# A change to a kernel

A Trainium2 kernel in Tile. Each change is traced through the code before it is run; then its result is given, and at the end why.

## The inputs

From the reference program:

~~~python
D_MODEL = 1024
BATCH = 1
SEQ = 1024
DEPTH = 2
GRID_W = 64
CTX_LEN = 256
EPS = 1e-6
POOL_WINDOWS = (2, 4, 8, 16)
POOL_GROUPS = len(POOL_WINDOWS)
POOL_GROUP_DIM = D_MODEL // 8
POOL_WIDTH = POOL_GROUPS * POOL_GROUP_DIM
SGU_HEADS = 4
SGU_HEAD_DIM = D_MODEL // 8
SGU_WIDTH = SGU_HEADS * SGU_HEAD_DIM
CHUNK = 128
AB_IN = 2 * POOL_WIDTH + 3 * SGU_WIDTH
AB_MIX = POOL_WIDTH + SGU_WIDTH
FNET_HEADS = 4
FNET_HEAD_DIM = D_MODEL // 8
FNET_WIDTH = FNET_HEADS * FNET_HEAD_DIM
MLA_HEADS = 8
QK_NOPE = 64
QK_ROPE = 32
V_DIM = 64
Q_LORA = D_MODEL // 4
KV_LORA = D_MODEL // 8
MLA_WIDTH = MLA_HEADS * V_DIM
CD_IN = 2 * FNET_WIDTH + Q_LORA + KV_LORA + QK_ROPE + MLA_WIDTH
CD_MIX = FNET_WIDTH + MLA_WIDTH
ROPE_AXIS = QK_ROPE // 2
ROPE_BASE = 10000.0
Q_BLOCK = 128
ALPHA = (2 * DEPTH) ** 0.25
BETA = (8 * DEPTH) ** -0.25
N_EVEN = (DEPTH + 1) // 2
N_ODD = DEPTH // 2
kernel_name = "hybrid_pool_sgu_fnet_mla_diffusion_block"
~~~

## The kernel

This version passes the check below. Parts that the changes do not touch are left out, as marked.

~~~python
import math
from contextlib import ExitStack
import numpy as np
import concourse.bass as bass
import concourse.tile as tile
from concourse import mybir
from concourse.masks import make_identity
F32 = mybir.dt.float32
F32R = mybir.dt.float32r
AF = mybir.ActivationFunctionType
ALU = mybir.AluOpType
AX = mybir.AxisListType
PSUM = bass.MemoryType.PSUM
DRAM = bass.MemoryType.DRAM
P = 128
D = 1024
S = 1024
C = 256
T = S + C
NT = T // P
NL = S // P
KT = D // P
EPS = 1e-6
ALPHA = 4 ** 0.25
WINDOWS = (2, 4, 8, 16)
HEADS = 8
ROPE = 32
NOPE = 64
VD = 64
DK = NOPE + ROPE
SCALE = DK ** -0.5
GRID_W = 64
R_C, R_CC, R_PS, R_G0, R_B0, R_BM0, R_BM1, R_QN, R_KN, R_ALL = 0, 8, 16, 20, 28, 36, 60, 84, 86, 87
def _f(ap):
    return ap.bitcast(F32)
def hybrid_block(tc, A):
    nc = tc.nc
    ctx = ExitStack()
    with ctx:
        _body(nc, tc, A, ctx)
def _body(nc, tc, A, ctx):
    def pool(name, bufs=1, side=None, space=None, stack=ctx):
        kw = {}
        if side:
            kw["side"] = side
        if space is not None:
            kw["space"] = space
        return stack.enter_context(tc.tile_pool(name=name, bufs=bufs, **kw))
    psums, st_ps = [], [ExitStack()]
    psums.append(pool("psum", space=PSUM, stack=st_ps[0]))
    def next_psum(name):
        st_ps[0].close()
        st_ps[0] = ctx.enter_context(ExitStack())
        psums.append(pool(name, space=PSUM, stack=st_ps[0]))
    con = pool("con")
    TR = (0, 5, 3, 5)
    def ps_mm(name, shape=(P, 512)):
        return psums[-1].tile(list(shape), F32, tag="mm", name=name, bufs=3)
    def ps_tr(name, shape=(P, 512)):
        return psums[-1].tile(list(shape), F32, tag="tr", name=name, bufs=TR[len(psums)])
    wp = pool("wp", bufs=2)
    keep = pool("keep")
    dram = pool("dram", space=DRAM)
    xn_d = dram.tile([S, D], F32, name="xn_d")
    ident = con.tile([P, P], F32, name="ident")
    make_identity(nc, ident)
    cols = con.tile([P, R_ALL], F32, name="cols")
    gate1_d = dram.tile([1, D], F32, name="gate1_d")
    def slot(pl, k, shape, dt, name):
        return pl.tile(shape, dt, tag=f"s{k}", name=name)
    def split(dH, dL, src, h="v", l="p"):
        if h == "v":
            nc.vector.tensor_copy(dH, src)
        else:
            nc.scalar.copy(dH, src)
        if l == "p":
            nc.gpsimd.tensor_sub(dL, src, _f(dH))
        else:
            nc.vector.tensor_sub(dL, src, _f(dH))
    class Weights:
        def __init__(self):
            self.order, self.state = [], {}
        def add(self, name, src, nk, n, dst=None, eng=None):
            self.order.append(name)
            self.state[name] = dict(src=src, nk=nk, n=n, dst=dst, eng=eng, todo=None)
        def fetch(self, name, lag=0.0, step=3.0, dst=None):
            w = self.state[name]
            if w["todo"] is not None:
                return
            nk, n = w["nk"], w["n"]
            if dst is None:
                h = wp.tile([P, 2048], F32R, tag="wH", name="wH_" + name)
                l = wp.tile([P, 2048], F32R, tag="wL", name="wL_" + name)
            else:
                h, l = dst
            h = h[:, :nk * n].rearrange("p (k n) -> p k n", k=nk)
            l = l[:, :nk * n].rearrange("p (k n) -> p k n", k=nk)
            w["hl"], w["todo"] = (h, l), []
            per = max(1, min(nk, 1024 // n))
            eng = w["eng"] or ("v", "p")
            for i, k0 in enumerate(range(0, nk, per)):
                kk = min(per, nk - k0)
                def step_fn(i=i, k0=k0, kk=kk):
                    split(h[:, k0:k0 + kk, :], l[:, k0:k0 + kk, :], w["raw"][i], eng[0], eng[1])
                def dma_fn(i=i, k0=k0, kk=kk):
                    raw = wp.tile([P, 1024], F32, tag="raw", name=f"raw_{name}_{k0}", bufs=3)
                    rv = raw[:, :kk * n].rearrange("p (k n) -> p k n", k=kk)
                    nc.sync.dma_start(out=rv, in_=w["src"][:, k0:k0 + kk, :])
                    w.setdefault("raw", {})[i] = rv
                w["todo"].append([dma_fn, step_fn, 0])
            for i, it in enumerate(w["todo"]):
                if i < 2:
                    self._go(it, 1)
                defer(lag + i * step, lambda it=it, i=i: (self._go(it, 2), i + 2 < len(w["todo"]) and
                                                         self._go(w["todo"][i + 2], 1)))
        @staticmethod
        def _go(it, upto):
            while it[2] < upto:
                it[it[2]]()
                it[2] += 1
        def use(self, name, ahead=True, lag=4.0, step=3.0):
            self.fetch(name)
            for it in self.state[name]["todo"]:
                self._go(it, 2)
            i = self.order.index(name)
            if ahead and i + 1 < len(self.order):
                self.fetch(self.order[i + 1], lag, step)
            return self.state[name]["hl"]
    W = Weights()
    def w_cols(w, c0, n):
        return w[:, c0:c0 + n].rearrange("(k p) n -> p k n", p=P)
    clock = [0.0]
    queue = []
    busy = [False]
    def defer(dt, fn):
        queue.append((clock[0] + dt, fn))
        queue.sort(key=lambda q: q[0])
    def tick(upto=None):
        if busy[0]:
            return
        busy[0] = True
        while queue and queue[0][0] <= (clock[0] if upto is None else upto):
            queue.pop(0)[1]()
        busy[0] = False
    def flush():
        tick(1e18)
    def spread(fns, dt, lag=0.0):
        for i, fn in enumerate(fns):
            defer(lag + i * dt, fn)
    def mm3(out, terms):
        width = 1
        for d_ in out.shape[1:]:
            width *= d_
        n = 3 * len(terms)
        i = 0
        for aH, aL, bH, bL in terms:
            for a, b in ((aH, bH), (aH, bL), (aL, bH)):
                nc.tensor.matmul(out, lhsT=a, rhs=b, start=(i == 0), stop=(i == n - 1))
                i += 1
            clock[0] += 3 * max(0.107, width * 0.000422)
            if i < n:
                tick()
    def rsqrt(sp, v, n, name, bias=EPS):
        s = sp.tile([P, n], F32, tag="rs_s", name="rs_s" + name, bufs=2)
        e = sp.tile([P, n], F32, tag="rs_e", name="rs_e" + name, bufs=2)
        r = sp.tile([P, n], F32, tag="rs_r", name="rs_r" + name, bufs=2)
        t = sp.tile([P, n], F32, tag="rs_t", name="rs_t" + name, bufs=2)
        nc.vector.tensor_scalar(e, v, 1.0, bias, op0=ALU.mult, op1=ALU.add)
        nc.scalar.activation(s, e, AF.Sqrt)
        nc.vector.reciprocal(r, s)
        nc.vector.tensor_mul(t, r, r)
        nc.vector.tensor_mul(t, t, e)
# ... lines 173 to 177 left out
    rows = ld.tile([R_ALL, P], F32, name="rows")
# ... lines 179 to 186 left out
    ones = hp.tile([P, P], F32, name="ones")
    nc.gpsimd.memset(ones, 1.0)
    tb = hp.tile([P, 8], F32, name="tb")
    scv = hp.tile([P, 2, KT], F32, name="scv")
    mod0 = hp.tile([P, 16, 2], F32, name="mod0")
    mod1 = hp.tile([P, 16, 2], F32, name="mod1")
# ... lines 193 to 207 left out
    mrow = ld.tile([2, 2048], F32, name="mrow")
# ... lines 209 to 216 left out
    def build_block(xs, sc_of, sh_of, hl, name):
        def step(kp):
            pt = ps_tr(f"pt{name}_{kp}", (P, 2, 256))
            for kk in range(2):
                for i in range(2):
                    k = 2 * kp + kk
                    nc.tensor.transpose(pt[:, kk, i * P:(i + 1) * P], xs[i][:, k * P:(k + 1) * P], ident)
            clock[0] += 0.44
            h32 = hp.tile([P, 2, 256], F32, tag="h32", name=f"h32{name}_{kp}", bufs=2)
            for kk in range(2):
                k = 2 * kp + kk
                nc.scalar.activation(h32[:, kk, :], pt[:, kk, :], AF.Identity, bias=sh_of(k), scale=sc_of(k))
            split(hl[:, 0, 2 * kp:2 * kp + 2, :], hl[:, 1, 2 * kp:2 * kp + 2, :], h32, "v", "p" if kp % 2 else "v")
# ... lines 230 to 241 left out
        hl = slot(keep if b in (0, 1) else var, b, [P, 2, KT, 256], F32R, f"h0_{b}")
        cnd = 0 if b < 4 else 1
        steps.append(build_block(xs, lambda k, cnd=cnd: mod0[:, 8 + k, cnd:cnd + 1],
                                 lambda k, cnd=cnd: mod0[:, k, cnd:cnd + 1], hl, f"a{b}"))
# ... lines 246 to 253 left out
    Y = [s_.rearrange("p (t k c) -> p t k c", t=4, k=KT) for s_ in S567]
    spare = S567[2][:, 2048:4096]
    gate0 = spare.rearrange("p (a d) -> p a d", a=2)
    def y_of(seg, k):
        return Y[seg][:, 0:(4 if seg < 2 else 2), k, :]
    SEG = ((0, 512), (512, 512), (1024, 256))
    def t_group(wh, wl, hs, evac, segs=(0, 1, 2)):
        for sg in segs:
            n = SEG[sg][1]
            for j in range(2):
                ps = ps_mm("ps_mm")
                for bb in range(n // 256):
                    h = hs[2 * sg + bb]
                    mm3(ps[:, bb * 256:(bb + 1) * 256],
                        [(wh[:, k, j * P:(j + 1) * P], wl[:, k, j * P:(j + 1) * P], h[:, 0, k, :], h[:, 1, k, :])
                         for k in range(KT)])
                evac(sg, j, ps[:, :n])
                tick()
# ... lines 272 to 276 left out
    def aux(src, nk, n, h, l, name):
        raw = wp.tile([P, 1024], F32, tag="raw", name="raw_" + name, bufs=3)
        rv = raw[:, :nk * n].rearrange("p (k n) -> p k n", k=nk)
        nc.sync.dma_start(out=rv, in_=src)
        split(h, l, raw[:, :nk * n], "v", "p")
    def weighted(w, c0, cnds, acc, name, done):
        def step(k):
            raw = wp.tile([P, 1024], F32, tag="raw", name=f"rawm{name}{k}", bufs=3)
            nc.sync.dma_start(out=raw, in_=w[k * P:(k + 1) * P, c0:c0 + 1024])
            def add():
                for i, cn in enumerate(cnds):
                    s = scv[:, cn, k:k + 1]
                    for q in range(2):
# ... lines 290 to 295 left out
                        else:
                            tmp = hp.tile([P, 512], F32, tag="h32", name="tmp", bufs=2)
# ... lines 298 to 303 left out
    def gate_rows(b, cnds, dst, name):
        def done(acc):
            out = dst
            if out is None:
                out = wp.tile([P, 1024], F32, tag="raw", name="gate1", bufs=3).rearrange("p (a d) -> p a d", a=1)
            br = wp.tile([P, D], F32, tag="raw", name="br" + name, bufs=3)
# ... lines 310 to 320 left out
    def mod_cols(q):
        def done(acc):
            ps = ps_tr("ps_t1", (P, 8, 2))
            def one(i, j):
                nc.tensor.matmul(ps[:, j, i:i + 1], lhsT=acc(i, slice(j * P, (j + 1) * P)), rhs=ones[:, 0:1],
                                 start=True, stop=True)
                clock[0] += 0.21
            spread([lambda i=i, j=j: one(i, j) for i in range(2) for j in range(8)] + [lambda: mod_add(q, ps)], 1.4)
        return done
    def mod_add(q, ps):
        m = mod1[:, q * 8:(q + 1) * 8, :]
        for c2 in range(2):
            nc.vector.tensor_add(m[:, :, c2], ps[:, :, c2], cols[:, R_BM1 + 8 * q:R_BM1 + 8 * q + 8])
        if q == 1:
            fold()
    def fold():
        nc.vector.tensor_scalar(mod1[:, 8:16, :], mod1[:, 8:16, :], 1.0, 1.0, op0=ALU.mult, op1=ALU.add)
        for c2 in range(2):
            nc.vector.tensor_mul(tb, mod1[:, 8:16, c2], cols[:, R_B0:R_B0 + 8])
            nc.vector.tensor_add(mod1[:, 0:8, c2], mod1[:, 0:8, c2], tb)
            nc.vector.tensor_mul(mod1[:, 8:16, c2], mod1[:, 8:16, c2], cols[:, R_G0:R_G0 + 8])
    def acc_in(slab):
        def acc(i, c):
            h, o = c.start // 512, c.start % 512
            a0 = (2 * i + h) * D + 512 + o
            return slab[:, a0:a0 + c.stop - c.start]
        return acc
# ... lines 348 to 353 left out
    pwH = pp.tile([P, 4 * P], F32R, name="pwH")
    pwL = pp.tile([P, 4 * P], F32R, name="pwL")
    ec = pp.tile([P, 4, 32], F32, name="ec")
    nc.gpsimd.dma_start(out=ec, in_=A["edge"].partition_broadcast(P))
    PADW = 8 + S + 8 + C + 8
    OFF = (8, 8 + 512, 8 + S + 8)
    half_done = set()
    def pool_sums(g, a):
        cur, m = a, 0
        for lv in range(g + 1):
            nx = pp.tile([P, PADW], F32, tag="S", name=f"S{g}{lv}", bufs=2)
# ... lines 365 to 370 left out
        for q, e0 in enumerate((8, S, 8 + S + 8, 8 + S + C)):
            nc.gpsimd.tensor_mul(cur[:, e0:e0 + 8], cur[:, e0:e0 + 8], ec[:, g, q * 8:(q + 1) * 8])
        return cur
    def pool_diff(g, a, cur, sg):
        n, o = SEG[sg][1], OFF[sg]
        d32 = spare[:, PADW:PADW + 512]
        dH = pp.tile([P, 512], F32R, tag="dH", name="dH")
        dL = pp.tile([P, 512], F32R, tag="dL", name="dL")
        nc.vector.scalar_tensor_tensor(d32[:, :n], cur[:, o:o + n], 1.0 / WINDOWS[g], a[:, o:o + n],
                                       op0=ALU.mult, op1=ALU.subtract)
        split(dH[:, :n], dL[:, :n], d32[:, :n], "s", "v")
        defer(4.0, lambda: pool_mix(g, sg, dH, dL))
    def pool_mix(g, sg, dH, dL):
        n = SEG[sg][1]
        ps = ps_tr("ps_p")
        mm3(ps[:, :n], [(pwH[:, g * P:(g + 1) * P], pwL[:, g * P:(g + 1) * P], dH[:, :n], dL[:, :n])])
        y, pv, sc = y_of(sg, g), ps[:, :n].rearrange("p (t c) -> p t c", c=P), cols[:, R_PS + g:R_PS + g + 1]
        if (sg, g) in half_done:
            nc.vector.scalar_tensor_tensor(y, pv, sc, y, op0=ALU.mult, op1=ALU.mult)
        else:
            nc.scalar.activation(y, pv, AF.Copy, scale=sc)
        half_done.add((sg, g))
    def pool_group(g, a, lag, step):
        cur = pool_sums(g, a)
        spread([lambda sg=sg: pool_diff(g, a, cur, sg) for sg in range(3)], step, lag)
    for ch in (1, 0):
# ... lines 397 to 399 left out
        pads = [pp.tile([P, PADW], F32, tag="pad", name=f"pad{ch}"), spare[:, 0:PADW]]
        for pd in pads:
            for a0 in (0, 8 + S, PADW - 8):
                nc.gpsimd.memset(pd[:, a0:a0 + 8], 0.0)
        def ev_a(sg, j, ps, pads=pads):
            nc.scalar.copy(pads[j][:, OFF[sg]:OFF[sg] + SEG[sg][1]], ps)
        t_group(wh, wl, h0, ev_a)
# ... lines 407 to 409 left out
        def ev_ga(sg, j, ps, ch=ch):
            g = 2 * ch + j
            y, pv, n = y_of(sg, g), ps.rearrange("p (t c) -> p t c", c=P), SEG[sg][1]
            if (sg, g) in half_done:
                sl = hp.tile([P, 512], F32, tag="h32", name="slg", bufs=2)[:, :n]
                nc.scalar.activation(sl, ps, AF.Silu)
                nc.vector.tensor_mul(y, sl.rearrange("p (t c) -> p t c", c=P), y)
            else:
                nc.scalar.activation(y, pv, AF.Silu)
            half_done.add((sg, g))
# ... lines 420 to 424 left out
    wsH = sv.tile([P, 4 * P], F32R, name="wsH")
    wsL = sv.tile([P, 4 * P], F32R, name="wsL")
    bsb = sv.tile([P, 4, P], F32, name="bsb")
    aux(A["ab_sgu_wT"], 4, P, wsH, wsL, "ws")
    nc.gpsimd.dma_start(out=bsb, in_=A["ab_sgu_b"].partition_broadcast(P))
    def v_norm(ch, t, vr):
        mv = sv.tile([P, 4, 2], F32, tag="mv", name="mv", bufs=2)
        for j in range(4):
            bs = sv.tile([P, 6], F32, tag="bs", name="bs", bufs=4)
# ... lines 434 to 436 left out
        vH = sv.tile([P, 512], F32R, tag="vH", name="vH", bufs=3)
        vL = sv.tile([P, 512], F32R, tag="vL", name="vL", bufs=3)
# ... lines 439 to 444 left out
    def v_gate(ch, t, vH, vL):
        pf = ps_tr("pf", (P, 2, P))
        for j in range(2):
            hd = 2 * ch + j
            mm3(pf[:, j, :], [(vH[:, j * P:(j + 1) * P], vL[:, j * P:(j + 1) * P],
                               wsH[:, hd * P:(hd + 1) * P], wsL[:, hd * P:(hd + 1) * P])])
        nc.vector.tensor_add(Y[t // 4][:, t % 4, 4 + 2 * ch:6 + 2 * ch, :], pf, bsb[:, 2 * ch:2 * ch + 2, :])
    for ch in range(2):
        wh, wl = W.use(f"v{ch}")
        for t in range(NT):
# ... lines 455 to 458 left out
            if t % 2 == 0:
                vr = hp.tile([P, 512], F32, tag="h32", name="vr", bufs=2)
# ... lines 461 to 464 left out
    for ch in range(2):
        wh, wl = W.use(f"u{ch}")
        def ev_u(sg, j, ps, ch=ch):
            y = y_of(sg, 4 + 2 * ch + j)
            nc.vector.tensor_mul(y, ps.rearrange("p (t c) -> p t c", c=P), y)
        t_group(wh, wl, h0, ev_u)
    for ch in range(2):
        wh, wl = W.use(f"gb{ch}")
        def ev_g(sg, j, ps, ch=ch):
            y = y_of(sg, 4 + 2 * ch + j)
            sl = hp.tile([P, 512], F32, tag="h32", name="sl", bufs=2)
            n = SEG[sg][1]
            nc.scalar.activation(sl[:, :n], ps, AF.Silu)
            nc.vector.tensor_mul(y, sl[:, :n].rearrange("p (t c) -> p t c", c=P), y)
# ... lines 479 to 503 left out
    def y_split(t):
        yhl = lp.tile([P, 2, KT, P], F32R, tag="yhl", name=f"yhl{t}", bufs=2)
        split(yhl[:, 0], yhl[:, 1], Y[t // 4][:, t % 4], "v", "p" if t else "v")
        return yhl
    def y_mm(ps, yhl, n):
        wh, wl = wo[n]
        mm3(ps[:, (n % 2) * 256:(n % 2 + 1) * 256],
            [(yhl[:, 0, k, :], yhl[:, 1, k, :], wh[:, k, :], wl[:, k, :]) for k in range(KT)])
    def residual(r, bs, ps, q, gate, res):
        c = slice(q * 512, (q + 1) * 512)
        nc.vector.tensor_mul(r[:, c], ps, gate[:, c])
        nc.vector.scalar_tensor_tensor(r[:, c], res[:, c], ALPHA, r[:, c], op0=ALU.mult, op1=ALU.add)
        nc.vector.bn_stats(bs[:, q, :], r[:, c])
    def row_norm(sp, r, bs, name):
        mv = sp.tile([P, 2], F32, tag="mv", name="mv" + name, bufs=2)
        nc.vector.bn_aggr(mv, bs.rearrange("p a b -> p (a b)"))
        rs = rsqrt(sp, mv[:, 1:2], 1, name)
        nb = sp.tile([P, 1], F32, tag="nb", name="nb" + name, bufs=2)
        nc.vector.tensor_scalar(nb, mv[:, 0:1], rs, -1.0, op0=ALU.mult, op1=ALU.mult)
        return rs, nb
# ... lines 524 to 526 left out
        nc.scalar.activation(r, r, AF.Identity, bias=nb, scale=rs)
# ... lines 528 to 540 left out
    for t in range(NT):
# ... lines 542 to 556 left out
        xt = wp.tile([P, D], F32, tag="raw", name=f"xr{t}", bufs=3)
        nc.sync.dma_start(out=xt, in_=src)
        r = S567[t // 4][:, (t % 4) * D:(t % 4 + 1) * D]
        bs = lp.tile([P, 2, 6], F32, tag="bs", name=f"bs{t}", bufs=2)
# ... lines 561 to 577 left out
    cH = slot(keep, 0, [P, 2 * S + T], F32R, "cH")
    keep2 = pool("keep2", stack=st_k)
    cL = keep2.tile([P, 2 * S + T], F32R, name="cL")
    krn = keep2.tile([P, NT, ROPE], F32, name="krn")
    st_lq, st4 = ExitStack(), ExitStack()
    lq = pool("lq", stack=st_lq)
    def c_post(t, ps, ss):
        lat = t < NL
        rs = rsqrt(lq, ss, 2, "q")
        z = lq.tile([P, 384], F32, tag="z", name="z", bufs=2)
        if lat:
            nc.vector.tensor_scalar(z[:, 0:256], ps[:, 0:256], rs[:, 0:1], None, op0=ALU.mult)
        nc.vector.tensor_scalar(z[:, 256:384], ps[:, 256:384], rs[:, 1:2], None, op0=ALU.mult)
        nc.vector.tensor_copy(krn[:, t, :], ps[:, 384:416])
        defer(2.0, lambda: c_turn(t, z))
    def c_turn(t, z):
        lat = t < NL
        js = range(0 if lat else 2, 3)
        pt = ps_tr("pt_c", (P, 3, P))
# ... lines 597 to 599 left out
        zt = lq.tile([P, 3, P], F32, tag="zt", name="zt", bufs=2)
# ... lines 601 to 608 left out
    for t in range(NT):
# ... lines 610 to 613 left out
        ps = ps_mm("ps_c")
        mm3(ps[:, c0:416], [(h[:, 0, k, o:o + P], h[:, 1, k, o:o + P], halves[k // 4][0][:, k % 4, c0:416],
                             halves[k // 4][1][:, k % 4, c0:416]) for k in range(KT)])
        ss = lq.tile([P, 2], F32, tag="ss", name="ss", bufs=2)
        sq = lq.tile([P, 256], F32, tag="sq", name="sq", bufs=1)
# ... lines 619 to 625 left out
    def rope_k():
        ktab = lq.tile([P, 2, NL, ROPE], F32, name="ktab")
        nc.gpsimd.dma_start(out=ktab, in_=A["ropeN"])
        t1 = lq.tile([P, NL, ROPE], F32, name="t1")
        t2 = lq.tile([P, NL, ROPE], F32, name="t2")
        nc.vector.tensor_mul(t1, krn[:, 0:NL, :], ktab[:, 0])
        for ax in range(2):
            for hf in range(2):
                d0, s0 = ax * 16 + hf * 8, ax * 16 + (1 - hf) * 8
                nc.vector.tensor_mul(t2[:, :, d0:d0 + 8], krn[:, 0:NL, s0:s0 + 8], ktab[:, 1, :, d0:d0 + 8])
        nc.vector.tensor_add(krn[:, 0:NL, :], t1, t2)
    defer(6.0, rope_k)
    acc1 = lq.tile([P, D], F32, name="acc1")
    spread(weighted(wm1, 2048, (0,), lambda i, c: acc1[:, c], "g1", gate_rows(A["cd_b_mod"], (0,), None, "g1")), 3.8, 1.0)
    X = slot(var, 7, [P, NL, 512], F32, "X")
# ... lines 641 to 656 left out
    def fold_x(hd, dst):
        c = slice(hd * P, (hd + 1) * P)
        xm = fp.tile([P, 1024], F32, tag="xm", name="xm")
        xpp = fp.tile([P, 4, P], F32, tag="xpp", name="xpp")
        m3 = xm.rearrange("p (t c) -> p t c", c=P)
        nc.gpsimd.tensor_sub(m3[:, 0:4], X[:, 0:4, c], X[:, 4:8, c])
        nc.gpsimd.tensor_add(xpp, X[:, 0:4, c], X[:, 4:8, c])
        nc.gpsimd.tensor_add(m3[:, 4:6], xpp[:, 0:2], xpp[:, 2:4])
        nc.gpsimd.tensor_sub(m3[:, 6:8], xpp[:, 0:2], xpp[:, 2:4])
        split(dst[:, 0], dst[:, 1], xm, "s", "p")
        xh_of[hd] = dst
    defer(8.0, lambda: fold_x(0, fp.tile([P, 2, 1024], F32R, name="xh0")))
    for dst, nm in ((fg, "fg"), (dg, "dg")):
        for ch in range(2):
            wh, wl = W.use(f"{nm}{ch}")
            def ev_s(sg, j, ps, dst=dst, ch=ch):
                nc.scalar.activation(dst[:, 2 * ch + j, sg * 512:(sg + 1) * 512], ps, AF.Silu)
            t_group(wh, wl, h1, ev_s, (0, 1))
    flush()
    k1H, k1L = W.use("k1", lag=0.0, step=0.0)
    k2H, k2L = W.use("k2", ahead=False)
    YT = [slot(var, 2 + pr, [P, 2, 2, S], F32R, f"YT{pr}") for pr in range(2)]
    xs4 = slot(var, 4, [P, 2, 2, 1024], F32R, "xs4")
    uv = slot(var, 5, [P, 2, 2, 1024], F32R, "uv")
    def stage1(hd):
        xh = xh_of[hd]
        def xt_(hl, i):
            return xh[:, hl, i * P:(i + 1) * P]
        po = ps_mm("po")
        mm3(po, [(xt_(0, i), xt_(1, i), k1H[:, i, :], k1L[:, i, :]) for i in range(4)])
        pe = ps_mm("pe")
        mm3(pe[:, 0:256], [(xt_(0, 4 + i), xt_(1, 4 + i), k2H[:, i, :], k2L[:, i, :]) for i in range(2)])
        mm3(pe[:, 256:512], [(xt_(0, 6 + i), xt_(1, 6 + i), k2H[:, 2 + i, :], k2L[:, 2 + i, :]) for i in range(2)])
        uvh = uv[:, hd % 2]
        po3 = po.rearrange("p (v n) -> p v n", v=2)
# ... lines 692 to 695 left out
        u5 = fp.tile([P, 2], F32, tag="u5", name="u5", bufs=2)
        for e in range(2):
            nc.vector.tensor_copy(u5[:, e:e + 1], pe[:, 128:129])
        nc.scalar.copy(odd[0], po3)
        nc.vector.tensor_sub(odd[1], po3, _f(odd[0]))
        nc.scalar.copy(even[0], pe4)
        for v in range(2):
            nc.vector.tensor_sub(even[1][:, v], pe4[:, v], _f(even[0][:, v]))
        for i in range(2):
            nc.vector.tensor_scalar(uvh[:, i, 768:769], u5[:, 0:1], 0.0, 0.0, op0=ALU.mult, op1=ALU.mult)
        u5r = fp.tile([P, 2, 2], F32R, tag="u5r", name="u5r", bufs=2)
        split(u5r[:, 0, :], u5r[:, 1, :], u5, "v", "v")
        return uvh, u5r
    def stage2(hd, uvh, u5r):
        cs = lambda hl, v: (k2H, k2L)[hl][:, 4, v * P:(v + 1) * P]
        pP = ps_tr("pP")
        pQ = ps_tr("pQ")
        p5 = ps_tr("p5", (P, 2))
        mm3(pQ, [(cs(0, 1), cs(1, 1), uvh[:, 0, 512:1024], uvh[:, 1, 512:1024])])
        mm3(pP, [(cs(0, 0), cs(1, 0), uvh[:, 0, 0:512], uvh[:, 1, 0:512])])
        mm3(p5, [(cs(0, 0), cs(1, 0), u5r[:, 0, :], u5r[:, 1, :])])
        qs = fp.tile([P, 512], F32, tag="xpp", name="qs")
        nc.scalar.copy(qs, pQ)
        y = fp.tile([P, S], F32, tag="xm", name="y")
        nc.vector.tensor_sub(y[:, 1:512:2], pP[:, 0:256], qs[:, 0:256])
        nc.vector.tensor_add(y[:, 1023:512:-2], pP[:, 0:256], qs[:, 0:256])
        nc.vector.tensor_sub(y[:, 0:512:4], pP[:, 256:384], qs[:, 256:384])
        nc.vector.tensor_add(y[:, 1020:512:-4], pP[:, 257:384], qs[:, 257:384])
        nc.vector.tensor_sub(y[:, 2:512:4], pP[:, 384:512], qs[:, 384:512])
        nc.vector.tensor_add(y[:, 1022:512:-4], pP[:, 384:512], qs[:, 384:512])
        nc.vector.tensor_copy(y[:, 512:513], p5[:, 0:1])
        yt = YT[hd // 2]
        split(yt[:, hd % 2, 0], yt[:, hd % 2, 1], y, "s", "p")
    fold_x(1, xs4[:, 1])
    mid = {}
    for hd in range(5):
# ... lines 732 to 738 left out
    for ot in range(4):
        for q in range(2):
            ps = ps_mm("ps_y")
            s = slice(q * 512, (q + 1) * 512)
            mm3(ps, [(fwH[:, i, ot * P:(ot + 1) * P], fwL[:, i, ot * P:(ot + 1) * P],
                      YT[i // 2][:, i % 2, 0, s], YT[i // 2][:, i % 2, 1, s]) for i in range(4)])
            nc.vector.tensor_mul(fg[:, ot, s], ps, fg[:, ot, s])
# ... lines 746 to 750 left out
    st5 = ExitStack()
    ap_ = pool("ap", side="right", stack=st5)
    wqH, wqL = W.use("wq", lag=0.0, step=0.0)
    wkH, wkL = W.use("wk", ahead=False)
    kT = [ap_.tile([DK, 2, T], F32R, name=f"kT{i}") for i in range(2)]
    tab = ap_.tile([P, S], F32, name="tab")
    nc.gpsimd.dma_start(out=tab[NOPE:DK], in_=A["ropeT"][:, 0, :])
    nc.gpsimd.dma_start(out=tab[DK:P], in_=A["ropeT"][:, 1, :])
    krp = [ap_.tile([P, 256], F32, tag=f"{nm}", name="krp", bufs=1) for nm in ("o", "qsw")]
    ckH = cH[:, 2 * S:2 * S + T]
    ckL = cL[:, 2 * S:2 * S + T]
    for i in range(2):
        nc.vector.memset(krp[i][:, 0:DK], 0.0)
    for t in range(NT):
        nc.vector.tensor_copy(krp[t % 2][:, NOPE:DK], krn[:, t, :])
        pt = ps_tr("pt_k")
        nc.tensor.transpose(pt[:DK, :P], krp[t % 2][:, 0:DK], ident)
        s = slice(t * P, (t + 1) * P)
        for i in range(2):
            nc.scalar.copy(kT[i][NOPE:DK, 0, s], pt[NOPE:DK, :P])
        nc.vector.tensor_sub(kT[0][NOPE:DK, 1, s], pt[NOPE:DK, :P], _f(kT[0][NOPE:DK, 0, s]))
        nc.vector.tensor_sub(kT[1][NOPE:DK, 1, s], pt[NOPE:DK, :P], _f(kT[1][NOPE:DK, 0, s]))
    qT_of, V_of, P_of, mx_of = {}, {}, {}, {}
    def k_piece(hd, sg):
        a0, n = SEG[sg]
        pk = ps_tr("pk")
        cw = slice(hd * NOPE, (hd + 1) * NOPE)
        mm3(pk[0:NOPE, :n], [(wkH[:, 0, cw], wkL[:, 0, cw], ckH[:, a0:a0 + n], ckL[:, a0:a0 + n])])
        kt = kT[hd % 2]
        nc.scalar.copy(kt[0:NOPE, 0, a0:a0 + n], pk[0:NOPE, :n])
        nc.vector.tensor_sub(kt[0:NOPE, 1, a0:a0 + n], pk[0:NOPE, :n], _f(kt[0:NOPE, 0, a0:a0 + n]))
    def q_piece(hd, qq):
        if hd not in qT_of:
            qT_of[hd] = ap_.tile([DK, 2, S], F32R, tag="qT", name=f"qT{hd}", bufs=2)
        qT = qT_of[hd]
        s = slice(qq * 256, (qq + 1) * 256)
        pq = ps_tr("pq")[:, 0:256]
        cw = slice(hd * P, (hd + 1) * P)
        mm3(pq, [(wqH[:, k, cw], wqL[:, k, cw], cH[:, k * S + qq * 256:k * S + qq * 256 + 256],
                  cL[:, k * S + qq * 256:k * S + qq * 256 + 256]) for k in range(2)])
        q32 = ap_.tile([P, 256], F32, tag="q32", name="q32", bufs=1)
        qs = ap_.tile([P, 256], F32, tag="qsw", name="qsw", bufs=1)
        nc.scalar.activation(q32, pq, AF.Copy, scale=SCALE)
        nc.vector.tensor_mul(qs[NOPE:DK], q32[DK:P], tab[DK:P, s])
        nc.gpsimd.tensor_mul(q32[NOPE:DK], q32[NOPE:DK], tab[NOPE:DK, s])
        nc.gpsimd.tensor_add(q32[NOPE:DK], q32[NOPE:DK], qs[NOPE:DK])
        split(qT[:, 0, s], qT[:, 1, s], q32[0:DK], "s", "p")
    def v_piece(pr, t):
        if pr not in V_of:
            V_of[pr] = ap_.tile([P, NT, 2, 2, VD], F32R, tag="V", name=f"V{pr}", bufs=2)
        V = V_of[pr]
        pv = ps_tr("pv")[:, 0:P]
        ts_ = slice(t * P, (t + 1) * P)
        cw = slice(512 + pr * P, 512 + (pr + 1) * P)
        mm3(pv, [(ckH[:, ts_], ckL[:, ts_], wkH[:, 0, cw], wkL[:, 0, cw])])
        pv3 = pv.rearrange("p (h d) -> p h d", d=VD)
        nc.scalar.copy(V[:, t, :, 0, :], pv3)
        nc.vector.tensor_sub(V[:, t, :, 1, :], pv3, _f(V[:, t, :, 0, :]))
    def s_piece(i, j):
        hd, qt = i // NL, i % NL
        qT, kt = qT_of[hd], kT[hd % 2]
        k0, n = SEG[j]
        qs_ = slice(qt * P, (qt + 1) * P)
        if j == 0:
            mx_of[i] = ap_.tile([P, 10], F32, tag="mx", name="mx", bufs=4), []
        mx, sc = mx_of[i]
        if j < 2:
            sc.append(psums[-1].tile([P, 512 + 512 * j], F32, tag=f"s{j}", name=f"s{j}", bufs=2 - j))
        ps = sc[0][:, :] if j == 0 else sc[1][:, (j - 1) * 512:(j - 1) * 512 + n]
        mm3(ps, [(qT[:, 0, qs_], qT[:, 1, qs_], kt[:, 0, k0:k0 + n], kt[:, 1, k0:k0 + n])])
        if j == 0:
            nc.vector.tensor_reduce(out=mx[:, 0:1], in_=ps, axis=AX.X, op=ALU.max)
        if j < 2:
            return
        nc.vector.tensor_reduce(out=mx[:, 1:2], in_=sc[1][:, 0:768], axis=AX.X, op=ALU.max)
        nc.vector.tensor_reduce(out=mx[:, 3:4], in_=mx[:, 0:2], axis=AX.X, op=ALU.max, negate=True)
        p32 = ap_.tile([P, T], F32, tag="p32", name=f"p32_{i}", bufs=5)
        for e, (e0, en) in ((1, (512, 768)), (0, (0, 512))):
            nc.scalar.activation(p32[:, e0:e0 + en], sc[e][:, :en], AF.Exp, bias=mx[:, 3:4], scale=1.0,
                                 accum_out=mx[:, 4 + e:5 + e])
        nc.vector.tensor_reduce(out=mx[:, 7:8], in_=mx[:, 4:6], axis=AX.X, op=ALU.add)
        nc.vector.reciprocal(mx[:, 8:9], mx[:, 7:8])
        nc.gpsimd.tensor_scalar(p32, p32, mx[:, 8:9], 1.0, op0=ALU.mult, op1=ALU.mult)
        P_of[i] = p32
    pT_of, av_of = {}, {}
    def t_piece(B, kp):
        pt = ps_tr("pt_p")
        for kk in range(2):
            for i in range(2):
                k = 2 * kp + kk
                nc.tensor.transpose(pt[:, kk * 256 + i * P:kk * 256 + (i + 1) * P],
                                    P_of[2 * B + i][:, k * P:(k + 1) * P], ident)
        pT = ap_.tile([P, 2, 512], F32R, tag="pT", name="pT", bufs=3)
        nc.scalar.copy(pT[:, 0, :], pt)
        nc.vector.tensor_sub(pT[:, 1, :], pt, _f(pT[:, 0, :]))
        pT_of[B, kp] = pT
    def a_piece(B, kp):
        hd, qb = B // 4, B % 4
        if kp == 0:
            av_of[B] = psums[-1].tile([P, 256], F32, tag="av", name="av", bufs=1)
        av = av_of[B]
        pT = pT_of.pop((B, kp))
        for kk in range(2):
            k = 2 * kp + kk
            vv = V_of[hd // 2][:, k, hd % 2].rearrange("p a d -> p (a d)")
            for hl in (1, 0):
                nc.tensor.matmul(av, lhsT=vv, rhs=pT[:, hl, kk * 256:(kk + 1) * 256],
                                 start=(k == 0 and hl == 1), stop=(k == NT - 1 and hl == 0))
        if kp < NT // 2 - 1:
            return
        o = ap_.tile([P, 256], F32, tag="o", name="o", bufs=1)
        lo, hi = (slice(0, 64), slice(64, 128)) if hd % 2 == 0 else (slice(64, 128), slice(0, 64))
        nc.scalar.copy(o[lo], av[hi])
        nc.vector.tensor_add(o[lo], av[lo], o[lo])
        dv = dg[lo, hd // 2, qb * 256:(qb + 1) * 256]
        nc.gpsimd.tensor_mul(dv, dv, o[lo])
    NB = HEADS * 4
    LEAD = 4
    LAG = 2
    ORDER = "TSXATSXATSSXATSXATSXA"
    for sg in range(3):
        k_piece(0, sg)
    for qq in range(4):
        q_piece(0, qq)
    for i in range(LEAD):
        for j in range(3):
            s_piece(i, j)
        for t in range(i * 3, min(NT, i * 3 + 3)):
            v_piece(0, t)
    behind = []
    for B in range(NB):
        hd, qb = B // 4, B % 4
        extra = {}
        if hd + 1 < HEADS:
            n_ = hd + 1
            if qb == 0:
                extra = {0: (k_piece, n_, 0), 1: (k_piece, n_, 1), 2: (k_piece, n_, 2), 3: (q_piece, n_, 0),
                         4: (q_piece, n_, 1)}
            elif qb == 1:
                extra = {0: (q_piece, n_, 2), 2: (q_piece, n_, 3)}
            elif hd < HEADS - 2:
                v0 = 5 * (hd % 2) + 2 * (qb - 2)
                extra = {1: (v_piece, hd // 2 + 1, v0), 3: (v_piece, hd // 2 + 1, v0 + 1)}
                if qb == 3:
                    extra[4] = (v_piece, hd // 2 + 1, v0 + 2)
        nxt = [(i, j) for i in (2 * B + LEAD, 2 * B + LEAD + 1) if i < HEADS * NL for j in range(3)]
        kp, xp_ = 0, 0
        for tok in ORDER:
            if tok == "T":
                t_piece(B, kp)
                behind.append((B, kp))
                kp += 1
            elif tok == "S" and nxt:
                s_piece(*nxt.pop(0))
            elif tok == "X":
                if xp_ in extra:
                    fn, a1, a2 = extra[xp_]
                    fn(a1, a2)
                xp_ += 1
            elif tok == "A" and len(behind) > LAG:
                a_piece(*behind.pop(0))
        if hd == HEADS - 1 and qb == 0:
            W.fetch("z0", 2.0, 0.0)
            W.fetch("z1", 2.0, 0.0)
        clock[0] += 8.0
        tick()
    for bk in behind:
        a_piece(*bk)
    flush()
    st5.close()
    st_k.close()
    next_psum("psum_b")
    st6 = ExitStack()
    fin = pool("fin", stack=st6)
    wo = [W.use("z0", ahead=False), W.use("z1", ahead=False)]
    for n in (2, 3):
        hl = fin.tile([P, 2, 2048], F32R, name=f"wz{n}")
        W.state[f"z{n}"]["eng"] = (("v", "p"), ("s", "v"))[n - 2]
        W.fetch(f"z{n}", 0.0, 0.0, dst=(hl[:, 0, :], hl[:, 1, :]))
        wo.append(W.use(f"z{n}", ahead=False))
    gate1 = fin.tile([P, D], F32, name="gate1")
    nc.gpsimd.dma_start(out=gate1, in_=gate1_d.partition_broadcast(P))
    vec = {}
    for nm in ("ab_ln_g", "ab_ln_b", "cd_ln_g", "cd_ln_b"):
        vec[nm] = fin.tile([P, D], F32, name="v_" + nm)
        nc.gpsimd.dma_start(out=vec[nm], in_=A[nm].partition_broadcast(P))
    def z_ready(t):
        s = slice(t * P, (t + 1) * P)
        yhl = fin.tile([P, 2, KT, P], F32R, tag="yhl", name=f"yz{t}", bufs=2)
        for i, src in enumerate((fg, dg)):
            k = slice(4 * i, 4 * i + 4)
            split(yhl[:, 0, k], yhl[:, 1, k], src[:, :, s], "v", "p" if i else "v")
        xt = fin.tile([P, D], F32, tag="xt", name=f"xf{t}", bufs=2)
        nc.sync.dma_start(out=xt, in_=xn_d[s, :])
        nc.gpsimd.tensor_mul(xt, xt, vec["ab_ln_g"])
        nc.gpsimd.tensor_add(xt, xt, vec["ab_ln_b"])
        return yhl, xt
    ready = [z_ready(0), z_ready(1)]
    for t in range(NL):
        yhl, xt = ready[t]
        r = fin.tile([P, D], F32, tag="r", name=f"rz{t}", bufs=2)
        bs = fin.tile([P, 2, 6], F32, tag="bs", name=f"bz{t}", bufs=2)
        for q in range(2):
# ... lines 954 to 956 left out
            residual(r, bs, ps, q, gate1, xt)
        if t + 2 < NL:
            ready.append(z_ready(t + 2))
        rs, nb = row_norm(fin, r, bs, f"z{t}")
        for q in range(2):
            c = slice(q * 512, (q + 1) * 512)
            nc.scalar.activation(r[:, c], r[:, c], AF.Identity, bias=nb, scale=rs)
            nc.vector.tensor_mul(r[:, c], r[:, c], vec["cd_ln_g"][:, c])
            nc.vector.tensor_add(r[:, c], r[:, c], vec["cd_ln_b"][:, c])
# ... lines 966 to 968 left out
def _tables():
    edge = np.ones((4, 32), np.float32)
    for g, w in enumerate(WINDOWS):
        for si, L in enumerate((S, C)):
            t = np.arange(L)
            cnt = np.clip(t + w - w // 2, 0, L) - np.clip(t - w // 2, 0, L)
# ... lines 975 to 982 left out
    m = np.arange(128)[None, :]
    a0 = 2 * np.pi * ((n * 4 * m) % 1024) / 1024
    s0 = np.sin(a0)
    s0[:, 0] = np.cos(np.pi * np.arange(256))
    a2 = 2 * np.pi * ((n * (4 * m + 2)) % 1024) / 1024
    i = np.arange(128)
    ac = 2 * np.pi * ((i[:, None] * i[None, :]) % 128) / 128
    nrm = 1.0 / math.sqrt(1024 * 128)
    dft2 = np.concatenate([
        np.concatenate([np.cos(a0), s0], 1),
        np.concatenate([np.cos(a2), np.sin(a2)], 1),
        np.concatenate([np.cos(ac) * nrm, np.sin(ac) * nrm], 1)], 0)
    rowp = (np.arange(S) // GRID_W).astype(np.float32)
    colp = (np.arange(S) % GRID_W).astype(np.float32)
    inv = (np.float32(10000.0) ** (-np.arange(0, 16, 2, dtype=np.float32) / np.float32(16))).astype(np.float32)
    cos = np.zeros((S, ROPE), np.float32)
    sin = np.zeros((S, ROPE), np.float32)
    for ax, pos in enumerate((rowp, colp)):
        ang = (pos[:, None] * inv).astype(np.float32)
        for hf in range(2):
            o = ax * 16 + hf * 8
            cos[:, o:o + 8] = np.cos(ang)
            sin[:, o:o + 8] = np.sin(ang) * (-1.0 if hf == 0 else 1.0)
    ropeT = np.stack([cos.T, sin.T], 1)
    ropeN = np.stack([cos.reshape(NL, P, ROPE), sin.reshape(NL, P, ROPE)], 0).transpose(2, 0, 1, 3)
    return {"edge": edge, "dft1": dft1.astype(np.float32), "dft2": dft2.astype(np.float32),
            "ropeT": ropeT, "ropeN": np.ascontiguousarray(ropeN)}
def _layout(inputs):
# ... lines 1011 to 1021 left out
    a["ab_sgu_b"] = g["ab_sgu_b"][0]
    wq = g["cd_w_q_up"][0].reshape(256, HEADS, DK)
    rope = wq[:, :, NOPE:]
    swap = rope.reshape(256, HEADS, 2, 2, 8)[:, :, :, ::-1, :].reshape(256, HEADS, ROPE)
    a["cd_w_q"] = np.concatenate([wq, swap], 2).reshape(256, HEADS * P)
    wkv = g["cd_w_kv_up"][0].reshape(P, HEADS, NOPE + VD)
    a["cd_w_kv"] = np.concatenate([wkv[:, :, :NOPE].reshape(P, -1), wkv[:, :, NOPE:].reshape(P, -1)], 1)
    a.update(_tables())
    return {k: np.ascontiguousarray(v) for k, v in a.items()}
def kernel(**inputs):
    import concourse.bacc as bacc
    from concourse.bass_utils import run_bass_kernel_spmd
    arrays = _layout(inputs)
    nc = bacc.Bacc("TRN2", target_bir_lowering=False, num_devices=1)
    A = {k: nc.dram_tensor(f"in_{k}", v.shape, F32, kind="ExternalInput").ap() for k, v in arrays.items()}
    A["out"] = nc.dram_tensor("out_x", (S, D), F32, kind="ExternalOutput").ap()
    with tile.TileContext(nc) as tc:
        hybrid_block(tc, A)
    r = run_bass_kernel_spmd(nc, [{f"in_{k}": v for k, v in arrays.items()}], core_ids=[0])
    return r.results[0]["out_x"].reshape(1, S, D)
~~~

## The check

Each version is built for the chip and then run in the instruction-level simulator with its race detector on. The run must end, and the outputs must be finite and agree with the reference within bounds. A version can fail by a data race, a semaphore race, a deadlock, NaN or inf, wrong values, a read of memory that it has not written, or a refusal by the build. The simulator fills memory that was never written with NaN and refuses most reads of bytes that still belong to an earlier tile. Tile gives a tile its slot at its first write; tiles of one tag take their slots in the order in which the code first writes them, while other ready work may be reordered; a deadlock over slots is found when the kernel is built.

## Change 1, to the kernel above

~~~diff
--- before.py
+++ after.py
@@ -54,6 +54,7 @@
         psums.append(pool(name, space=PSUM, stack=st_ps[0]))
     con = pool("con")
     TR = (0, 5, 3, 5)
+    PATTERN = ("SEMHSRxSLdMMyTAHTEzLXAxHTEyLXoz", "SEMHSRxSLdMMyATHAEzLTHAELXo")
     def ps_mm(name, shape=(P, 512)):
         return psums[-1].tile(list(shape), F32, tag="mm", name=name, bufs=3)
     def ps_tr(name, shape=(P, 512)):
@@ -770,15 +771,30 @@
             nc.scalar.copy(kT[i][NOPE:DK, 0, s], pt[NOPE:DK, :P])
         nc.vector.tensor_sub(kT[0][NOPE:DK, 1, s], pt[NOPE:DK, :P], _f(kT[0][NOPE:DK, 0, s]))
         nc.vector.tensor_sub(kT[1][NOPE:DK, 1, s], pt[NOPE:DK, :P], _f(kT[1][NOPE:DK, 0, s]))
-    qT_of, V_of, P_of, mx_of = {}, {}, {}, {}
+    qT_of, V_of, P_of, mx_of, pT_of = {}, {}, {}, {}, {}
+    todo = {c: [] for c in "SMERGTHLAodXxyz"}
+    def put(c, *fns):
+        todo[c[0]].append((c, fns))
+    def run(tokens):
+        for t in tokens:
+            if todo[t]:
+                c, fns = todo[t].pop(0)
+                fns[0]()
+                if len(fns) > 1:
+                    put(c[1:], *fns[1:])
+    def pin(ins):
+        return tc.keep_in_program_order(ins)
+    def mm3p(out, aH, aL, bH, bL):
+        for i, (a, b) in enumerate(((aH, bH), (aH, bL), (aL, bH))):
+            pin(nc.tensor.matmul(out, lhsT=a, rhs=b, start=(i == 0), stop=(i == 2)))
     def k_piece(hd, sg):
         a0, n = SEG[sg]
         pk = ps_tr("pk")
         cw = slice(hd * NOPE, (hd + 1) * NOPE)
-        mm3(pk[0:NOPE, :n], [(wkH[:, 0, cw], wkL[:, 0, cw], ckH[:, a0:a0 + n], ckL[:, a0:a0 + n])])
+        mm3p(pk[0:NOPE, :n], wkH[:, 0, cw], wkL[:, 0, cw], ckH[:, a0:a0 + n], ckL[:, a0:a0 + n])
         kt = kT[hd % 2]
-        nc.scalar.copy(kt[0:NOPE, 0, a0:a0 + n], pk[0:NOPE, :n])
-        nc.vector.tensor_sub(kt[0:NOPE, 1, a0:a0 + n], pk[0:NOPE, :n], _f(kt[0:NOPE, 0, a0:a0 + n]))
+        put("xy", lambda: pin(nc.scalar.copy(kt[0:NOPE, 0, a0:a0 + n], pk[0:NOPE, :n])),
+            lambda: pin(nc.vector.tensor_sub(kt[0:NOPE, 1, a0:a0 + n], pk[0:NOPE, :n], _f(kt[0:NOPE, 0, a0:a0 + n]))))
     def q_piece(hd, qq):
         if hd not in qT_of:
             qT_of[hd] = ap_.tile([DK, 2, S], F32R, tag="qT", name=f"qT{hd}", bufs=2)
@@ -786,15 +802,27 @@
         s = slice(qq * 256, (qq + 1) * 256)
         pq = ps_tr("pq")[:, 0:256]
         cw = slice(hd * P, (hd + 1) * P)
-        mm3(pq, [(wqH[:, k, cw], wqL[:, k, cw], cH[:, k * S + qq * 256:k * S + qq * 256 + 256],
-                  cL[:, k * S + qq * 256:k * S + qq * 256 + 256]) for k in range(2)])
-        q32 = ap_.tile([P, 256], F32, tag="q32", name="q32", bufs=1)
-        qs = ap_.tile([P, 256], F32, tag="qsw", name="qsw", bufs=1)
-        nc.scalar.activation(q32, pq, AF.Copy, scale=SCALE)
-        nc.vector.tensor_mul(qs[NOPE:DK], q32[DK:P], tab[DK:P, s])
-        nc.gpsimd.tensor_mul(q32[NOPE:DK], q32[NOPE:DK], tab[NOPE:DK, s])
-        nc.gpsimd.tensor_add(q32[NOPE:DK], q32[NOPE:DK], qs[NOPE:DK])
-        split(qT[:, 0, s], qT[:, 1, s], q32[0:DK], "s", "p")
+        n = 0
+        for k in range(2):
+            x = slice(k * S + qq * 256, k * S + qq * 256 + 256)
+            for a, b in ((wqH, cH), (wqH, cL), (wqL, cH)):
+                pin(nc.tensor.matmul(pq, lhsT=a[:, k, cw], rhs=b[:, x], start=(n == 0), stop=(n == 5)))
+                n += 1
+        t32 = []
+        def take():
+            t32.append(ap_.tile([P, 256], F32, tag="q32", name="q32", bufs=1))
+            pin(nc.scalar.activation(t32[0], pq, AF.Copy, scale=SCALE))
+        def turn():
+            q32 = t32[0]
+            qs = ap_.tile([P, 256], F32, tag="qsw", name="qsw", bufs=1)
+            pin(nc.vector.tensor_mul(qs[NOPE:DK], q32[DK:P], tab[DK:P, s]))
+            pin(nc.gpsimd.tensor_mul(q32[NOPE:DK], q32[NOPE:DK], tab[NOPE:DK, s]))
+            pin(nc.gpsimd.tensor_add(q32[NOPE:DK], q32[NOPE:DK], qs[NOPE:DK]))
+        def parts():
+            q32 = t32[0]
+            pin(nc.scalar.copy(qT[:, 0, s], q32[0:DK]))
+            pin(nc.gpsimd.tensor_sub(qT[:, 1, s], q32[0:DK], _f(qT[:, 0, s])))
+        put("xyz", take, turn, parts)
     def v_piece(pr, t):
         if pr not in V_of:
             V_of[pr] = ap_.tile([P, NT, 2, 2, VD], F32R, tag="V", name=f"V{pr}", bufs=2)
@@ -802,10 +830,10 @@
         pv = ps_tr("pv")[:, 0:P]
         ts_ = slice(t * P, (t + 1) * P)
         cw = slice(512 + pr * P, 512 + (pr + 1) * P)
-        mm3(pv, [(ckH[:, ts_], ckL[:, ts_], wkH[:, 0, cw], wkL[:, 0, cw])])
+        mm3p(pv, ckH[:, ts_], ckL[:, ts_], wkH[:, 0, cw], wkL[:, 0, cw])
         pv3 = pv.rearrange("p (h d) -> p h d", d=VD)
-        nc.scalar.copy(V[:, t, :, 0, :], pv3)
-        nc.vector.tensor_sub(V[:, t, :, 1, :], pv3, _f(V[:, t, :, 0, :]))
+        put("xy", lambda: pin(nc.scalar.copy(V[:, t, :, 0, :], pv3)),
+            lambda: pin(nc.vector.tensor_sub(V[:, t, :, 1, :], pv3, _f(V[:, t, :, 0, :]))))
     def s_piece(i, j):
         hd, qt = i // NL, i % NL
         qT, kt = qT_of[hd], kT[hd % 2]
@@ -814,36 +842,42 @@
         if j == 0:
             mx_of[i] = ap_.tile([P, 10], F32, tag="mx", name="mx", bufs=4), []
         mx, sc = mx_of[i]
+        ps = psums[-1].tile([P, n], F32, tag="mm", name=f"s{j}", bufs=4)
+        sc.append(ps)
+        mm3p(ps, qT[:, 0, qs_], qT[:, 1, qs_], kt[:, 0, k0:k0 + n], kt[:, 1, k0:k0 + n])
+        def top():
+            pin(nc.vector.tensor_reduce(out=mx[:, j:j + 1], in_=ps, axis=AX.X, op=ALU.max))
+            if j == 2:
+                pin(nc.vector.tensor_reduce(out=mx[:, 3:4], in_=mx[:, 0:3], axis=AX.X, op=ALU.max, negate=True))
         if j < 2:
-            sc.append(psums[-1].tile([P, 512 + 512 * j], F32, tag=f"s{j}", name=f"s{j}", bufs=2 - j))
-        ps = sc[0][:, :] if j == 0 else sc[1][:, (j - 1) * 512:(j - 1) * 512 + n]
-        mm3(ps, [(qT[:, 0, qs_], qT[:, 1, qs_], kt[:, 0, k0:k0 + n], kt[:, 1, k0:k0 + n])])
-        if j == 0:
-            nc.vector.tensor_reduce(out=mx[:, 0:1], in_=ps, axis=AX.X, op=ALU.max)
-        if j < 2:
+            put("M", top)
             return
-        nc.vector.tensor_reduce(out=mx[:, 1:2], in_=sc[1][:, 0:768], axis=AX.X, op=ALU.max)
-        nc.vector.tensor_reduce(out=mx[:, 3:4], in_=mx[:, 0:2], axis=AX.X, op=ALU.max, negate=True)
         p32 = ap_.tile([P, T], F32, tag="p32", name=f"p32_{i}", bufs=5)
-        for e, (e0, en) in ((1, (512, 768)), (0, (0, 512))):
-            nc.scalar.activation(p32[:, e0:e0 + en], sc[e][:, :en], AF.Exp, bias=mx[:, 3:4], scale=1.0,
-                                 accum_out=mx[:, 4 + e:5 + e])
-        nc.vector.tensor_reduce(out=mx[:, 7:8], in_=mx[:, 4:6], axis=AX.X, op=ALU.add)
-        nc.vector.reciprocal(mx[:, 8:9], mx[:, 7:8])
-        nc.gpsimd.tensor_scalar(p32, p32, mx[:, 8:9], 1.0, op0=ALU.mult, op1=ALU.mult)
         P_of[i] = p32
-    pT_of, av_of = {}, {}
+        def raise_(e):
+            e0, en = SEG[e]
+            pin(nc.scalar.activation(p32[:, e0:e0 + en], sc[e], AF.Exp, bias=mx[:, 3:4], scale=1.0,
+                                     accum_out=mx[:, 4 + e:5 + e]))
+        def inv():
+            pin(nc.vector.tensor_reduce(out=mx[:, 7:8], in_=mx[:, 4:7], axis=AX.X, op=ALU.add))
+            pin(nc.vector.reciprocal(mx[:, 8:9], mx[:, 7:8]))
+            pin(nc.gpsimd.tensor_scalar(p32, p32, mx[:, 8:9], 1.0, op0=ALU.mult, op1=ALU.mult))
+        put("MEEER", top, lambda: raise_(0), lambda: raise_(1), lambda: raise_(2), inv)
     def t_piece(B, kp):
         pt = ps_tr("pt_p")
         for kk in range(2):
             for i in range(2):
                 k = 2 * kp + kk
-                nc.tensor.transpose(pt[:, kk * 256 + i * P:kk * 256 + (i + 1) * P],
-                                    P_of[2 * B + i][:, k * P:(k + 1) * P], ident)
-        pT = ap_.tile([P, 2, 512], F32R, tag="pT", name="pT", bufs=3)
-        nc.scalar.copy(pT[:, 0, :], pt)
-        nc.vector.tensor_sub(pT[:, 1, :], pt, _f(pT[:, 0, :]))
-        pT_of[B, kp] = pT
+                pin(nc.tensor.transpose(pt[:, kk * 256 + i * P:kk * 256 + (i + 1) * P],
+                                        P_of[2 * B + i][:, k * P:(k + 1) * P], ident))
+        def high():
+            pT_of[B, kp] = ap_.tile([P, 2, 512], F32R, tag="pT", name="pT", bufs=3)
+            pin(nc.scalar.copy(pT_of[B, kp][:, 0, :], pt))
+        def low():
+            pT = pT_of[B, kp]
+            pin(nc.vector.tensor_sub(pT[:, 1, :], pt, _f(pT[:, 0, :])))
+        put("HLA", high, low, lambda: a_piece(B, kp))
+    av_of = {}
     def a_piece(B, kp):
         hd, qb = B // 4, B % 4
         if kp == 0:
@@ -853,69 +887,70 @@
         for kk in range(2):
             k = 2 * kp + kk
             vv = V_of[hd // 2][:, k, hd % 2].rearrange("p a d -> p (a d)")
-            for hl in (1, 0):
-                nc.tensor.matmul(av, lhsT=vv, rhs=pT[:, hl, kk * 256:(kk + 1) * 256],
-                                 start=(k == 0 and hl == 1), stop=(k == NT - 1 and hl == 0))
+            for hl in (0, 1):
+                pin(nc.tensor.matmul(av, lhsT=vv, rhs=pT[:, hl, kk * 256:(kk + 1) * 256],
+                                     start=(k == 0 and hl == 0), stop=(k == NT - 1 and hl == 1)))
         if kp < NT // 2 - 1:
             return
         o = ap_.tile([P, 256], F32, tag="o", name="o", bufs=1)
         lo, hi = (slice(0, 64), slice(64, 128)) if hd % 2 == 0 else (slice(64, 128), slice(0, 64))
-        nc.scalar.copy(o[lo], av[hi])
-        nc.vector.tensor_add(o[lo], av[lo], o[lo])
         dv = dg[lo, hd // 2, qb * 256:(qb + 1) * 256]
-        nc.gpsimd.tensor_mul(dv, dv, o[lo])
+        def join():
+            pin(nc.vector.tensor_add(o[lo], av[lo], o[lo]))
+            pin(nc.gpsimd.tensor_mul(dv, dv, o[lo]))
+        put("od", lambda: pin(nc.scalar.copy(o[lo], av[hi])), join)
     NB = HEADS * 4
     LEAD = 4
-    LAG = 2
-    ORDER = "TSXATSXATSSXATSXATSXA"
-    for sg in range(3):
-        k_piece(0, sg)
-    for qq in range(4):
-        q_piece(0, qq)
+    side = []
+    for n_ in range(1, HEADS):
+        for sg in range(3):
+            side.append((4 * n_ - 2, 4 * n_ - 6, k_piece, n_, sg))
+        for qq in range(4):
+            side.append((4 * n_ - 2 + qq, 4 * n_ - 6 + qq, q_piece, n_, qq))
+    for pr in range(1, HEADS // 2):
+        for t in range(NT):
+            side.append((8 * pr, 8 * pr - 8, v_piece, pr, t))
+    side.sort(key=lambda x: x[0])
+    def aside(B):
+        for x in side:
+            if x[1] <= B:
+                side.remove(x)
+                put("X", lambda: x[2](x[3], x[4]))
+                return
+    early = [(k_piece, 0, sg) for sg in range(3)] + [(q_piece, 0, qq) for qq in range(4)]
+    for fn, a1, a2 in early:
+        fn(a1, a2)
+        run("xyz")
+    vs = [(v_piece, 0, t) for t in range(NT)]
     for i in range(LEAD):
         for j in range(3):
-            s_piece(i, j)
-        for t in range(i * 3, min(NT, i * 3 + 3)):
-            v_piece(0, t)
-    behind = []
+            put("S", lambda i=i, j=j: s_piece(i, j))
+        run("SMSMSMEEER")
+        for _ in range(3):
+            if vs:
+                fn, a1, a2 = vs.pop(0)
+                fn(a1, a2)
+                run("xy")
+        run("z")
     for B in range(NB):
-        hd, qb = B // 4, B % 4
-        extra = {}
-        if hd + 1 < HEADS:
-            n_ = hd + 1
-            if qb == 0:
-                extra = {0: (k_piece, n_, 0), 1: (k_piece, n_, 1), 2: (k_piece, n_, 2), 3: (q_piece, n_, 0),
-                         4: (q_piece, n_, 1)}
-            elif qb == 1:
-                extra = {0: (q_piece, n_, 2), 2: (q_piece, n_, 3)}
-            elif hd < HEADS - 2:
-                v0 = 5 * (hd % 2) + 2 * (qb - 2)
-                extra = {1: (v_piece, hd // 2 + 1, v0), 3: (v_piece, hd // 2 + 1, v0 + 1)}
-                if qb == 3:
-                    extra[4] = (v_piece, hd // 2 + 1, v0 + 2)
-        nxt = [(i, j) for i in (2 * B + LEAD, 2 * B + LEAD + 1) if i < HEADS * NL for j in range(3)]
-        kp, xp_ = 0, 0
-        for tok in ORDER:
-            if tok == "T":
-                t_piece(B, kp)
-                behind.append((B, kp))
-                kp += 1
-            elif tok == "S" and nxt:
-                s_piece(*nxt.pop(0))
-            elif tok == "X":
-                if xp_ in extra:
-                    fn, a1, a2 = extra[xp_]
-                    fn(a1, a2)
-                xp_ += 1
-            elif tok == "A" and len(behind) > LAG:
-                a_piece(*behind.pop(0))
-        if hd == HEADS - 1 and qb == 0:
+        for half in range(2):
+            i = 2 * B + LEAD + half
+            if i < HEADS * NL:
+                for j in range(3):
+                    put("S", lambda i=i, j=j: s_piece(i, j))
+            if half == 0:
+                for kp in range(NT // 2):
+                    put("T", lambda B=B, kp=kp: t_piece(B, kp))
+            for _ in range(PATTERN[half].count("X")):
+                aside(B)
+            run(PATTERN[half])
+        if B == NB - 4:
             W.fetch("z0", 2.0, 0.0)
             W.fetch("z1", 2.0, 0.0)
         clock[0] += 8.0
         tick()
-    for bk in behind:
-        a_piece(*bk)
+    while any(todo.values()):
+        run("EMRTHLAodXxyz")
     flush()
     st5.close()
     st_k.close()
~~~

### Trace

1. The hunks in order.
 - `PATTERN`: two token strings.
 - `todo`, `put`, `run`: queues of closures, one per letter. `pin` wraps `tc.keep_in_program_order`, and `mm3p` is a pinned three-matmul product.
 - `k_piece`, `q_piece`, `v_piece`: matmuls at once into tag `tr`; evacuations are queued under x, y, z.
 - `s_piece`: tags `s0`/`s1` become one tag `mm`, `bufs=4`. Maxima go to M, exponentials to E, normalisation to R.
 - `t_piece`: transposes, then H (scalar), L (vector), A (tensor).
 - `a_piece`: hl order swapped; evacuation of `av` goes to o (scalar) and d (vector, gpsimd). `av` keeps `bufs=1`.
 - The main loop: `side`, `aside`, a new prologue, two halves per B, a draining loop.

2. PSUM room. Tag `tr` has TR[2] = 3 in this pool if one `next_psum` stands in the left-out lines; the old sum 3 + 2 + 2 + 1 = 8 banks fits that. New sum: tr 3 + mm 4 + av 1 = 8 banks of 2 KiB. Each s tile is at most 512 fp32, one bank. The space closes.

3. Softmax columns. `mx[:, j:j+1]` is written for j = 0, 1, 2, and the j = 2 call then reduces `mx[:, 0:3]`: all three are written by then, because M is first in, first out. Column 3 holds the negated maximum. `accum_out=mx[:, 4 + e:5 + e]` fills 4, 5, 6, and `inv` reads `mx[:, 4:7]`. The ranges from `SEG` cover 512 + 512 + 256 = 1280 = T. No unwritten read.

4. Do closures capture moving names? `put("S", lambda i=i, j=j: ...)` binds, and the T lambda binds B and kp. In `aside` the x is local to the call, which returns at once. In `k_piece` and the others each call has its own locals. Closed.

5. Side work: is it early enough? There are 2 + 1 = 3 X tokens per B. B=0 takes the three k pieces of head 1; B=1 takes q0, q1, q2; B=2 takes q3 and two k of head 2. Head 1's scores start at i=8, that is B=2. q0 is issued at half 0 of B=1 and its z is the last token of that half, so it is in time. For V of pair 1, B=4 and 5 take two pieces each and B=6 and 7 three each: 10 pieces. The last one's x falls in the seventh token of B=8, before the A tokens of that B. For kT, head n-2's last score is at B=4n-7 and `k_piece` for n opens at 4n-6. No overwrite before a read.

6. The prologue: `run("SMSMSMEEER")` empties each row block before the next, so in program order mm never holds more than 3 tiles. Four p32 tiles exist at the end, of 5.

7. Hand run, B=0, half 0: `S E M H S R x S L d M M y T A H T E z L X A x H T E y L X o z`. H, L, A are empty at first. T0, then A (nothing), H0, T1, L0, X, A0, H1, T2, L1. Left over: H of T2, A1, the E of segment 2, the x of the second X, and T3 and T4.
 Half 1: `S E M H S R x S L d M M y A T H A E z L T H A E L X o`. H2, L2, then A1, T3, H3, A2, L3, T4, H4, A3, L4. The A tokens were three, and A1, A2, A3 used them, so A4 of B=0 is left over. The final o finds its queue empty, because only the kp=4 call of `a_piece` puts "od".

8. p32 in half 1: the first E for i=2B+5 needs a sixth p32 while T4 still reads rows 2B and 2B+1. Scalar waits there for T4 (three tokens later). T4 needs a `tr` slot and the tensor queue in front of it: A2 needs H2 and L2, both earlier; T3's H3 stands before that E on scalar. Nothing in front of T4 needs the blocked E, so it resolves.

9. B=1, half 0. T0(1), then the first A token takes A4(0): it ends block 0 and does `put("od", ...)`. Then H0, T1, E, z, L0, X, and the second A token takes A0(1). There `kp == 0`, so `av_of[B] = psums[-1].tile([P, 256], F32, tag="av", name="av", bufs=1)` and the first matmul writes it. Are the readers of block 0's `av` already written? The half's d token came before A4(0). The o token is the last but one of this half. The d token with `join` comes as the tenth token of half 1. So A0(1) must wait for readers that come later in program order: `nc.scalar.copy(o[lo], av[hi])` and `nc.vector.tensor_add(o[lo], av[lo], o[lo])`.

10. Waiting alone is no fault; does the path to `join` pass through the stopped tensor queue? Scalar up to o: x of the X before A0(1), H1 of T1, an E of a score already made. All come from tensor work before A0(1), so o can run.
 Vector up to d in half 1: the third token M is `pin(nc.vector.tensor_reduce(out=mx[:, j:j + 1], in_=ps, ...))` for i=2·1+4+1=7, j=0. Its `ps` is written by the S at the start of half 1, through `mm3p`, each matmul pinned. That S stands after A0(1) on the tensor engine. `join` is pinned too, after that M on vector; L of T2(1), also before d, adds the same tie, T2 being after A0(1).

11. The cycle: A0(1) matmul waits for the single av slot; the slot waits for `join` of block 0; `join` follows M(7,0) on vector; M(7,0) waits for S(7,0); S(7,0) follows A0(1) on tensor. Could reordering break it? Every member goes through `pin`, so S may not pass A0(1) and `join` may not pass M. Could a second slot? `bufs=1`, and step 2 shows all 8 banks taken. The Trainium skill's PSUM page lists 8 banks per partition. The old code wrote copy and add inside `a_piece`, right after the last matmul and before the next block's first one; that order went with the deferral.

12. Remaining places: swapping hl keeps start on the first and stop on the last matmul, the same sum. `o` and `q32` stay at one buffer with each use queued in order. GPSIMD touches SBUF only. What `keep_in_program_order` does beyond its name is not printed; the reading taken is order per engine.

13. Weighing: values, ranges and space close. The cycle at B=1 over the one `av` slot holds on every pinned schedule and would be met while Tile allots slots, before any simulation. The forecast is a deadlock found at the build; the residual doubt is how strictly the pin binds.

Verdict before the run: it deadlocks (chance of passing: 7 in 100).

### Result

The version deadlocked.

~~~text
DeadlockException: Deadlock detected!
Tile wH_z0_12197 (needed by I-12209, InstTensorCopy from kernel.py::74) is waiting for a slot of tag 'wH' of pool 'wp' (bufs=2); all of that tag's slots are held by wH_wk_7875, wH_wq_7865.
Tile raw_z1_4_12207 (needed by I-12208, InstDMACopy from kernel.py::109) is waiting for a slot of tag 'raw' of pool 'wp' (bufs=3); all of that tag's slots are held by raw_z0_0_12199, raw_z0_4_12201, raw_z1_0_12205.
Tile av_8364 (needed by I-8365, InstMatmult from kernel.py::891) is waiting for a slot of tag 'av' (without tag= or offset=, a tile's tag is its name) of pool 'psum_a' (bufs=1); all of that tag's slots are held by av_8232.
If the tiles on a line above must be live at the same time, raise bufs= for their tag or give some of them another tag.
  line 1073, in kernel: with tile.TileContext(nc) as tc:
~~~

## Trying a fix

Step 11 found this fault: in the message, `av_8364`, needed by I-8365, `InstMatmult` at line 891, is block 1's tile, and `av_8232` is block 0's, holding the only slot. Both readers must be written before A0, so `a_piece` should drain `o` and `d` there.

~~~diff
--- before.py
+++ after.py
@@ -882,4 +882,5 @@
         hd, qb = B // 4, B % 4
         if kp == 0:
+            run("od")
             av_of[B] = psums[-1].tile([P, 256], F32, tag="av", name="av", bufs=1)
         av = av_of[B]
~~~

The copy and `join` now precede the next block's first matmul, so no pinned reader of `av` stands behind later tensor work. PSUM stays at 8 banks. Counted by hand in program order, `tr` holds at most 3 tiles, `mm` 3 of 4, `pT` 2 of 3. `p32` asks for a sixth tile, and T4 can free one. The `wH` and `raw` waits should clear once the pieces run. Doubt remains over a hidden scheduling tie, but a pass is likely. Chance of passing: 86 in 100.

The patched version passed the check.

The run confirms that draining `o` and `d` at `kp == 0` is enough, on the check alone; the patched version was not run on a chip. The patch cures the fault. "Both readers must be written before A0" is too strong: neither may stand behind work that waits for A0 or for what follows A0 on the tensor engine. It gives up deferring the copy and `join` past that matmul and leaves the `o` and `d` letters of `PATTERN` idle. No second place needs mending.

## Why change 1 failed

A reader that frees a `bufs=1` slot may not stand, in pinned order, behind work that waits for the matmul waiting for that slot, or behind work that waits for what follows that matmul on its engine. The rule comes from the slot count and `pin`. Before the change, `a_piece` wrote the copy and the add itself, ahead of the next block's first matmul, so no queue could hold them back. The `wH` and `raw` waits are likely consequences of the stall.

On a chip. The build stops while the instructions are being ordered, so no program exists and nothing reaches a chip.

The trace in hindsight. The forecast was right. Steps 9 to 11 decided it, and the run of the patched version bears them out.

Step 5 is false in "B=4 and 5 take two pieces each and B=6 and 7 three each": after the sort by first field, B=4 takes two, B=5 and B=6 three each, B=7 two. It is also false in "The last one's x falls in the seventh token of B=8": that x is the seventh token of the second half of B=7. Neither touches the verdict.

Step 2 rested on a left-out `next_psum`; the pool name `psum_a` in the message fits it. Step 12's doubt about `pin` is settled as far as this cycle goes.

To carry over. When the evacuation of a tile with `bufs=1` is moved from its producer into token queues under pinned order, run the tokens across a block boundary and check that every reader is issued before the next tile's first write, or at least not behind work, on any engine, that waits for what follows that write on the writing engine. With more buffers the same test applies to the tile that reuses the slot.
